# A change to a kernel

A Trainium2 kernel in raw Bass. Each change is traced through the code before it is run; then its result is given, and at the end why.

## The inputs

From the reference program:

~~~python
D_MODEL = 1024
BATCH = 1
SEQ = 512
DEPTH = 2
GRID_W = 64
CTX_LEN = 256
N_MIXERS = 2
N_A_LAYERS = (DEPTH + 1) // 2
N_B_LAYERS = DEPTH // 2
CHUNK = 64
EPS = 1e-6
N_MOD = 6
A_HEADS = 8
A_DK = D_MODEL // 16
A_DV = D_MODEL // 8
A_PROJ = 2 * A_HEADS * A_DK + 2 * A_HEADS * A_DV + 4 * A_HEADS
CONV_W = 5
B_HEADS = 8
B_DK = D_MODEL // B_HEADS
B_DV = D_MODEL // B_HEADS
B_PROJ = 2 * B_HEADS * B_DK + 2 * B_HEADS * B_DV
ROPE_BASE = 10000.0
N_EXPERTS = 16
EXPERT_FF = D_MODEL
CAPACITY_FACTOR = 2
DEPTH_2 = 1
MIX_WIDTH = D_MODEL
DA_HEADS = 4
DA_QK_DIM = 64
DA_V_DIM = 2 * DA_QK_DIM
DA_WIDTH = DA_HEADS * DA_V_DIM
GLA_HEADS = 4
GLA_V_DIM = 64
GLA_K_DIM = GLA_V_DIM // 2
GLA_WIDTH = GLA_HEADS * GLA_V_DIM
GLA_GATE_RANK = 16
GLA_GATE_NORM = 16.0
GLA_CHUNK = 64
POOL_WINDOWS = (2, 4, 8, 16)
POOL_GROUPS = 4
POOL_WIDTH = MIX_WIDTH - DA_WIDTH - GLA_WIDTH
POOL_GROUP_DIM = POOL_WIDTH // POOL_GROUPS
DA_Q_COLS = DA_HEADS * 2 * DA_QK_DIM
DA_V_COLS = DA_WIDTH
def setup_inputs(seed=0):
    out = dict(first_inputs(seed))
    for name, value in second_inputs(seed + 1).items():
        if name != "x":
            out[name + "_2"] = value
    return out
def setup_inputs(seed=0):
    import zlib
    import numpy as np
    out = dict(_drawn_inputs(seed))
    spreads = {}
    factors = {'norm_mix_g': 4.553,
     'norm_ffn_g': 4.888,
     'mlstm_conv_b': 8.0,
     'mlstm_igate_b': 8.0,
     'mlstm_head_norm_g': 5.833,
     'ret_group_norm_g': 8.0,
     'lambda_vecs_2': 5.166,
     'gla_gate_b_2': 5.596}
    for name, (base, spread) in spreads.items():
        noise = np.random.default_rng([zlib.crc32(name.encode()), seed]).standard_normal(out[name].shape)
        drawn = base * np.exp(spread * noise) if base else spread * noise
        out[name] = jnp.asarray(drawn.astype(out[name].dtype))
    for name, factor in factors.items():
        out[name] = (out[name] * factor).astype(out[name].dtype)
    return out
~~~

## The kernel

This version passes the check below. Parts that the changes do not touch are left out, as marked.

~~~python
from contextlib import ExitStack
import numpy as np
import concourse.bass as bass
from concourse import mybir
F32 = mybir.dt.float32
U32 = mybir.dt.uint32
ACT = mybir.ActivationFunctionType
ALU = mybir.AluOpType
AX_X = mybir.AxisListType.X
P = 128
D = 1024
KT = D // P
LAT, CTX = 512, 256
TOK = LAT + CTX
LT, CT = LAT // P, CTX // P
TT = LT + CT
# ... lines 17 to 20 left out
A_DK, DV = 64, 128
CONV_W = 5
EXPERTS = 16
CAP_LAT, CAP_CTX = 2 * LAT // EXPERTS, 2 * CTX // EXPERTS
GROUP = 32
# ... lines 26 to 44 left out
BOTH = ((0, LAT), (LAT, TOK))
LATENT = ((0, LAT),)
# ... lines 47 to 64 left out
class Steps:
    def __init__(self, eng, sem, at=0):
        self.eng, self.sem, self.at = eng, sem, at
    def __call__(self, ins):
        self.at += 1
        ins.then_inc(self.sem, 1)
        self.eng.wait_ge(self.sem, self.at)
class Kept:
    def __init__(self, nc, ctx):
        sb = lambda n, s: ctx.enter_context(nc.sbuf_tensor(n, s, F32))
        self.x = sb("x_feat", [P, KT, TOK])
        self.h = sb("h_feat", [P, KT, TOK])
        self.sumsq = sb("sumsq", [P, TOK])
        self.total = sb("total", [P, TT, 2])
        self.vec = sb("vec", [P, VEC_N, 1])
        self.mod = sb("mod", [P, DEPTH, 2, N_MOD * KT, 1])
        self.gain = sb("gain", [P, DEPTH, 2, 2, KT, 1])
        self.cond = sb("cond", [P, KT, 32])
        self.ident = sb("ident", [P, P])
        self.ones = sb("ones", [P, P])
    def col(self, name, n=0):
        return self.vec[:, VEC_AT[name] + n, :]
# ... lines 87 to 89 left out
def square_sums(ctx, nc, K, name, parts, ready, sq=None, pairs=False):
    if sq is None:
        sq = ctx.enter_context(nc.sbuf_tensor(f"{name}_sq", [P, 2, TOK], F32))
    def squares(act, sig, c=None):
# ... lines 94 to 104 left out
        step = Steps(pool, sig["sq_summed"])
# ... lines 106 to 117 left out
        for w, _, _ in layers:
# ... lines 119 to 121 left out
        self.sig = Signals(nc, name)
# ... lines 123 to 126 left out
        layer = max(n for n in range(len(self.layers)) if self.first[n] <= g)
# ... lines 128 to 131 left out
        _, kt, cols = self.layers[self.at]
        return self.slots[:, (self.first[self.at] + c) % self.SLOTS, 0:kt * cols].rearrange("p (k n) -> p k n", k=kt)
    def fill(self, sp, free, limit=None):
# ... lines 135 to 141 left out
    def wait(self, eng, c):
        g = self.first[self.at] + c
        eng.wait_ge(self.landed[g % self.SLOTS], 16 * (g // self.SLOTS + 1))
# ... lines 145 to 150 left out
        sb = lambda n, s: ctx.enter_context(nc.sbuf_tensor(f"{name}_{n}", s, F32))
        pb = lambda n, s: ctx.enter_context(nc.psum_tensor(f"{name}_{n}", s, F32))
        self.K, self.dram, self.sig, self.parts = K, dram, sig, parts
        self.w = sb("ada_w", [P, KT, D])
        self.row = sb("ada_row", [P, D // 4])
        self.ps, self.ps_t = pb("ada_ps", [P, 512]), pb("ada_pst", [P, 512])
    def products(self, pe, n, landed):
        sig = self.sig
# ... lines 159 to 173 left out
        sig, K = self.sig, self.K
        layer, part = self.parts[n]
        dve.wait_ge(sig["ada_turned"], n + 1)
        turned = self.ps_t[:, 0:2 * P].rearrange("p (b c r) -> p c b r", b=2, c=4)
        at = VEC_AT["ada_b"] + layer * 48 + part * KT
        bias = K.vec[:, at:at + KT, 0].rearrange("p (c b) -> p c b", b=2)
# ... lines 180 to 191 left out
class SideModulations(Modulations):
    PIECES = 4
    def __init__(self, nc, ctx, K, dram, sig, name, parts, room=None, blocks=None):
        sb = lambda n, s: ctx.enter_context(nc.sbuf_tensor(f"{name}_{n}", s, F32))
        self.K, self.dram, self.sig, self.parts = K, dram, sig, parts
        self.w = (sb("ada_w", [P, 2, D])[:] if room is None else room).rearrange("p q (c n) -> p q c n", c=4) \
            if blocks is None else blocks
        self.row = sb("ada_row", [P, D // 4])
        self.bank = bank = ctx.enter_context(nc.psum_tensor(f"{name}_ada_ps", [P, 512], F32))
        self.ps, self.ps_t = bank[:, 0:256], bank[:, 256:512]
# ... lines 202 to 204 left out
        layer, part = self.parts[m // self.PIECES]
# ... lines 206 to 208 left out
        sig = self.sig
# ... lines 210 to 230 left out
        self.K, self.dram, self.sig, self.rooms = K, dram, Signals(nc, "late"), (sixth, last)
# ... lines 232 to 238 left out
        self.row, self.ps, self.ps_t = row, bank[:, 0:256], bank[:, 256:512]
    def tensor(self, pe):
        sig = self.sig
        for n, (a, b) in enumerate(self.CUTS):
            pe.wait_ge(sig[f"landed_{n}"], 16)
            for k in range(a, b):
                for c in range(4):
                    mm = pe.matmul(self.ps[32 * c:32 * c + 32, :], self.K.cond[:, k], self.tile(k)[:, c * 256:(c + 1) * 256],
                                   start=(k == 0), stop=(k == KT - 1), skip_group_check=True)
        mm.then_inc(sig["product"], 1)
        pe.wait_ge(sig["row"], 1)
        for b in range(2):
            mm = pe.transpose(self.ps_t[:, b * P:(b + 1) * P], self.row[:, b * P:(b + 1) * P], self.K.ident[:])
        mm.then_inc(sig["turned"], 1)
    def keep_row(self, dve):
        dve.wait_ge(self.sig["product"], 1)
        dve.tensor_copy(self.row[:], self.ps).then_inc(self.sig["row"], 1)
    def finish(self, dve):
        K = self.K
        dve.wait_ge(self.sig["turned"], 1)
        turned = self.ps_t.rearrange("p (b c r) -> p c b r", b=2, c=4)
        bias = K.cols("ada_b", KT).rearrange("p (c b) -> p c b", b=2)
# ... lines 261 to 264 left out
    sig = Signals(nc, "first")
# ... lines 266 to 268 left out
        ps_c = ctx.enter_context(nc.psum_tensor("first_psc", [P, 512], F32))
        root = K.total[:, 0:TT, 0]
# ... lines 271 to 273 left out
            def _(sp):
                sp.dma_start(K.vec[:, :, 0], dram["vec"]).then_inc(sig["vec"], 16)
                for n, (a, b) in enumerate(halves):
                    sp.dma_start(K.x[:, a:b], dram["x"][:, a:b]).then_inc(sig[f"x_{n}"], 16)
                sp.dma_start(K.ident[:], dram["ident"]).then_inc(sig["ident"], 16)
                for n, (a, b) in enumerate(halves):
                    sp.dma_start(mods.w[:, a:b], dram["ada_w"][0, 1][:, a:b]).then_inc(sig[f"w_{n}"], 16)
                prefetch(sp)
            @block.scalar
            def _(act):
                act.wait_ge(sig["vec"], 16)
                act.wait_ge(sig["cleared"], 1)
                for r, who in enumerate(("c", "c_ctx")):
                    ins = act.activation(K.cond[:, :, r], K.cols(who, KT), ACT.Silu)
                ins.then_inc(sig["cond"], 1)
                for k in range(KT):
                    if k % 4 == 0:
                        act.wait_ge(sig[f"x_{k // 4}"], 16)
                    act.activation(K.h[:, k], K.x[:, k], ACT.Square).then_inc(sig["squared"], 1)
                act.wait_ge(sig["summed"], 1)
                act.activation(K.sumsq[:], ps_q[:, 0:TOK], ACT.Copy).then_inc(sig["kept"], 1)
                act.wait_ge(sig["columns"], 1)
                act.activation(root, ps_c[:, 0:TT], ACT.Sqrt, bias=K.col("eps"), scale=1.0 / (32 * D)).then_inc(sig["root"], 1)
            @block.gpsimd
            def _(pool):
                pool.memset(K.ones[:], 1.0).then_inc(sig["ones"], 1)
# ... lines 300 to 317 left out
            def _(dve):
                dve.memset(K.cond[:], 0.0).then_inc(sig["cleared"], 1)
                dve.wait_ge(sig["vec"], 16)
                dve.wait_ge(sig["root"], 1)
                dve.reciprocal(root, root)
                mods.evacuate(dve, 0)
    sig.release()
def dense(nc, K, dram, name, feed, rhs, segments, evacuate, by_token=0, engine="vector", beside=None, limit=None, between=None):
    _, kt, cols = feed.layers[feed.at]
    chunks = feed.chunks()
    per_chunk = by_token or cols // P
    sig = Signals(nc, name)
# ... lines 330 to 332 left out
        work = beside.get(which, (None, None))[when]
# ... lines 334 to 339 left out
        ps = ctx.enter_context(nc.psum_tensor(f"{name}_ps", [P, 2, 1024], F32))
        with nc.Block() as block:
            @block.sync
            def _(sp):
                other(sp, "sync", 0)
                feed.fill(sp, 0, limit)
                for c in range(chunks):
                    if feed.asked < (limit or feed.first[-1]):
                        sp.wait_ge(tile_done, (c + 1) * per_chunk)
                        feed.fill(sp, c + 1, limit)
                other(sp, "sync", 1)
            @block.gpsimd
            def _(pool):
                other(pool, "gpsimd", 0)
                other(pool, "gpsimd", 1)
# ... lines 355 to 391 left out
                def _(act):
                    other(act, "scalar", 0)
# ... lines 394 to 396 left out
                def _(dve):
                    other(dve, "vector", 0)
                    other(dve, "vector", 1)
    feed.done()
    sig.release()
def seven(nc, K, dram, name, feed, rhs, sums, evacuate, make=True, by_token=False, mods=(), room=None, on_scalar=None,
          after=None, beside=None, limit=None, norm=None):
    _, kt, cols = feed.layers[feed.at]
    pair = by_token or cols == P
    half, hk = rhs.shape[2] // 2, kt // 2
    width = cols if pair else cols // 2
    groups = feed.chunks() // (2 if pair else 1)
# ... lines 409 to 411 left out
    sig = Signals(nc, name)
# ... lines 413 to 429 left out
        S = ctx.enter_context(nc.sbuf_tensor(f"{name}_s", [P, 2, 3, hk, width], F32))
        keep = ctx.enter_context(nc.sbuf_tensor(f"{name}_keep", [P, 4, N], F32))
        first, fifth, U, V = (keep[:, n] for n in range(4))
        ps = ctx.enter_context(nc.psum_tensor(f"{name}_ps", [P, 7, 512], F32))
        side = SideModulations(nc, ctx, K, dram, sig, name, mods, room) if mods else None
        bank = lambda c, n: ps[:, 6 if n == 3 else 3 * (c % 2) + n, 0:N]
# ... lines 436 to 441 left out
            def _(sp):
                if "sync" in beside:
                    beside["sync"](sp, sig)
                feed.fill(sp, 0, limit)
                if side:
                    side.load(sp, 0)
                for c, (g, t) in enumerate(items):
                    for at in range(7):
                        m = piece_after.get((c, at))
                        if m is not None and m + 1 < 4 * len(mods):
                            side.load(sp, m + 1)
                    if t == per - 1 and feed.asked < (limit or feed.first[-1]):
                        sp.wait_ge(sig["product"], 7 * (c + 1))
                        feed.fill(sp, (g + 1) * (2 if pair else 1), limit)
            @block.gpsimd
            def _(pool):
                if "gpsimd" in beside:
                    beside["gpsimd"](pool, sig)
# ... lines 460 to 601 left out
    for room, n, half in rooms:
# ... lines 603 to 622 left out
class Norm:
    def __init__(self, K, segments, gain, shift, given=False, late=None):
        self.K, self.segments, self.gain, self.shift, self.given, self.late = K, segments, gain, shift, given, late
        self.tiles = segments[-1][1] // P
    def begin(self, nc, ctx, sig, name, ps, columns):
        self.sig, self.ps, self.columns = sig, ps, columns
        sb = lambda n, s: ctx.enter_context(nc.sbuf_tensor(f"{name}_{n}", s, F32))
        self.root = sb("norm_root", [P, TT])
        self.diag = self.K.sumsq[:].rearrange("p (t i) -> p t i", i=P)
    def wait(self, eng, k):
        eng.wait_ge(self.sig["normed"], k + 1)
    def tensor(self, pe):
        K, sig = self.K, self.sig
        if not self.given:
            for t in range(self.tiles):
                mm = pe.matmul(self.columns[:, t:t + 1], K.sumsq[:, t * P:(t + 1) * P], K.ones[:, 0:1], start=True, stop=True)
            mm.then_inc(sig["norm_summed"], 1)
        pe.wait_ge(sig["norm_diag"], 1)
        for a, b in self.segments:
            mm = pe.matmul(self.ps[:, a:b], K.ones[:], self.K.sumsq[:, a:b], start=True, stop=True)
        mm.then_inc(sig["norm_spread"], 1)
        if self.late:
            self.late.tensor(pe)
    def scalar(self, act, meanwhile=None):
        K, sig = self.K, self.sig
        if not self.given:
            act.wait_ge(sig["norm_summed"], 1)
            act.activation(self.root[:, 0:self.tiles], self.columns[:, 0:self.tiles], ACT.Sqrt, bias=K.col("eps"),
                           scale=1.0 / D).then_inc(sig["norm_root"], 1)
# ... lines 652 to 661 left out
    def vector(self, dve):
        K, sig, n = self.K, self.sig, self.tiles
        inverse = K.total[:, 0:n, 0]
# ... lines 665 to 672 left out
        for k in range(KT):
# ... lines 674 to 676 left out
            ins.then_inc(sig["scaled" if self.shift else "normed"], 1)
# ... lines 678 to 681 left out
class DoubleNorm:
    def __init__(self, K, once):
        self.K, self.once = K, once
    def begin(self, nc, ctx, sig, name, ps, columns):
        self.sig, self.ps = sig, ps
        sb = lambda n, s: ctx.enter_context(nc.sbuf_tensor(f"{name}_{n}", s, F32))
        self.mean, self.s, self.gains = sb("norm_mean", [P, LT]), sb("norm_s", [P, LT]), sb("norm_gains", [P, KT, 1])
        self.diag = sb("norm_diag", [P, 2, LT, P])
    def wait(self, eng, k):
        eng.wait_ge(self.sig["normed"], k + 1)
    def tensor(self, pe):
        for n in range(2):
            pe.wait_ge(self.sig["norm_diag"], n + 1)
            pe.matmul(self.ps[:, n * LAT:(n + 1) * LAT], self.K.ones[:], self.diag[:, n].rearrange("p t i -> p (t i)"),
                      start=True, stop=True).then_inc(self.sig["norm_spread"], 1)
    def scalar(self, act):
        K, sig = self.K, self.sig
        act.wait_ge(sig["norm_mean"], 1)
        act.activation(self.s[:], self.mean[:], ACT.Sqrt, bias=K.col("eps"), scale=1.0 / D).then_inc(sig["norm_root"], 1)
        act.wait_ge(sig["norm_spread"], 2)
        act.activation(self.once[:], self.ps[:, LAT:2 * LAT], ACT.Copy).then_inc(sig["once"], 1)
    def vector(self, dve):
        K, sig = self.K, self.sig
        step = Steps(dve, sig["norm_dve"])
        r = K.total[:, 0:LT, 0]
        spread = lambda col: (K.ident[:].unsqueeze(1).to_broadcast([P, LT, P]), col.unsqueeze(2).to_broadcast([P, LT, P]))
# ... lines 708 to 713 left out
        dve.tensor_tensor(self.diag[:, 0], *spread(self.s[:]), ALU.mult).then_inc(sig["norm_diag"], 1)
        dve.tensor_tensor(self.diag[:, 1], *spread(r), ALU.mult).then_inc(sig["norm_diag"], 1)
# ... lines 716 to 720 left out
def modulated_norm(K, layer, part, segments, given=False, late=None):
    return Norm(K, segments, lambda r, k: K.gain[:, layer, part, r, k, :],
                lambda r, k: K.mod[:, layer, r, 3 * part * KT + k, :], given, late)
# ... lines 724 to 743 left out
    steps(dve.tensor_tensor(out, s, y, ALU.subtract))
def log_sigmoid_on_scalar(act, sig, key, y):
    act.wait_ge(sig[key + "_abs"], 1)
# ... lines 747 to 768 stand in the diff
        pb = lambda n, s: ctx.enter_context(nc.psum_tensor(f"{name}_{n}", s, F32))
        ps_t = pb("pst", [P, 4, 512])
# ... lines 771 to 783 stand in the diff
                        sp.dma_start(by_rows("acc")[:, tt], zero[:]).then_inc(sig["zeroed"], 16)
                prefetch(sp)
                sp.wait_ge(sig["h_turned"], 2 * nt)
                prefetch_into_h(sp)
                if zero is not None:
# ... lines 789 to 882 stand in the diff
    both = nt == TT
    ns = CAP_LAT + (CAP_CTX if both else 0)
    G = ns // GROUP
    name = f"moe{layer}"
    streams = [(0, LT, 0, CAP_LAT)] + ([(LT, TT, CAP_LAT, ns)] if both else [])
    h_rows = dram[f"h_rows{layer}"]
    QUARTER = D // 4
    GATE, UP, DOWN = 0, 1, 2
    LAST, LATE = EXPERTS - 1, EXPERTS - 2
# ... lines 892 to 900 left out
    with ExitStack() as ctx:
        sb = lambda n, s, t=F32: ctx.enter_context(nc.sbuf_tensor(f"{name}_{n}", s, t))
        rows_id = sb("rows_id", [P, G, EXPERTS], U32)
        gates = sb("gates", [P, G, EXPERTS, 1])
        place = sb("place", [P, G, EXPERTS, 1])
        SLOTS = 12 if both else 14
        ring = sb("ring", [P, SLOTS, 2, D])
        sig = Signals(nc, name)
        flat_h = K.h[:].rearrange("p k t -> p (k t)")
        guests = [flat_h[:, n * 2 * D:(n + 1) * 2 * D].rearrange("p (m d) -> p m d", m=2) for n in range(3)]
        if not both:
            guests.append(K.x[:, :, LAT:TOK].rearrange("p (m q) c -> p m q c", m=2))
# ... lines 913 to 918 stand in the diff
            return ring[:, slot(n)] if slot(n) < SLOTS else guests[slot(n) - SLOTS]
        def has_landed(pe, n):
            pe.wait_ge(landed[slot(n)], 16 if n < AHEAD else 16 * ((n - AHEAD) // SLOTS + 2))
        def load_chunk(sp, n):
            chunk, to = dram[f"experts{layer}"][source[n]], home(n)
            if len(to.shape) == 4:
# ... lines 925 to 940 stand in the diff
            count = sbs("count", [P, LAT])
            alone_y = sbs("alone_y", [P, 2, G, QUARTER])
            last_y = alone_y[:, LAST % 2]
            onehot = sbs("onehot", [P, 2, G, LAT])
            sq = ring[:, 0:2].rearrange("p s m d -> p (s m d)").rearrange("p (n t) -> p n t", t=LAT)
            table = sbs("table", [P, 1])
            weigh = sbs("weigh", [P, KT, GROUP])
            ps = sub.enter_context(nc.psum_tensor(f"{name}_ps", [P, 8, 512], F32))
            sums_by_token = ps[:, 6, 0:GROUP * nt].rearrange("p (t n) -> p t n", n=GROUP)
            kept_sums = sbs("kept_sums", [P, len(streams) * P])
# ... lines 951 to 955 left out
            def product(pe, e, part, chunks=range(4), groups=range(G)):
                for c in chunks:
# ... lines 958 to 962 left out
                    for m in range(2):
                        k = 2 * c + m
                        for g in groups:
                            turned = hid_t[:, g] if part == DOWN else xs[:, e % 2, g]
# ... lines 967 to 972 left out
            units = [(r, dt) for r in range(len(streams)) for j in range(2) for dt in range(j, KT, 2)]
# ... lines 974 to 977 left out
            ROUND = len(units) // 4
            batches = [range(b, b + 4) for b in range(0, len(units), 4)]
            span = lambda u: (streams[units[u][0]][1] - streams[units[u][0]][0]) * P
            with nc.Block() as block:
                @block.sync
                def _(sp):
                    sp.dma_start(count[:], dram["count"]).then_inc(sig["count"], 16)
                    for n in range(AHEAD, len(source)):
                        last_user = n - AHEAD if n < AHEAD + SLOTS else n - SLOTS
                        sp.wait_ge(sig["w_used"], last_user + 1)
# ... lines 988 to 999 stand in the diff
                            pool.wait_ge(sig["added"], 16 * G * e)
                        acc = dram[f"acc{layer}"]
# ... lines 1002 to 1011 stand in the diff
                def _(pe):
                    def add_alone(e, batch):
                        at = ROUND * ALONE.index(e) + batch[0] // 4
                        if at >= 1:
                            pe.wait_ge(sig["alone_summed"], 4 * at)
                        if both:
                            for u in batch:
                                r, dt = units[u]
                                t0, t1, _, _ = streams[r]
# ... lines 1021 to 1025 left out
                    def spread_result(batch, result, which, place, begin, done):
                        r = units[batch[0]][0]
                        groups = range(streams[r][2] // GROUP, streams[r][3] // GROUP)
# ... lines 1029 to 1042 left out
                    def token_sums(batch):
                        for u in batch:
                            r, dt = units[u]
                            t0, t1, _, _ = streams[r]
# ... lines 1047 to 1055 left out
                    for e in range(LAST):
# ... lines 1057 to 1059 left out
                        if not both and e >= 1:
                            pe.wait_ge(sig["onehot"], G * e)
                            pe.wait_ge(sig["y"], e)
                            add_alone(e - 1, batches[0])
                        pe.wait_ge(sig["xs"], G + e + 1)
# ... lines 1065 to 1076 left out
                    pe.wait_ge(sig["onehot"], G * (2 if both else LAST))
                    pe.wait_ge(sig["y"], LAST)
                    pe.wait_ge(sig["silu"], EXPERTS)
                    add_alone(LATE, batches[0])
                    pe.wait_ge(sig["hid_t"], EXPERTS)
# ... lines 1082 to 1085 left out
                    pe.wait_ge(sig["onehot"], G * (2 if both else EXPERTS))
                    pe.wait_ge(sig["alone_summed"], len(units) * len(ALONE))
                    pe.wait_ge(sig["last_y"], len(streams))
# ... lines 1089 to 1099 left out
                def _(act):
# ... lines 1101 to 1109 left out
                    for e in range(LAST):
                        gate(e + 1)
                        if not both:
                            act.wait_ge(sig["w_used"], used_up(e, DOWN))
                            act.activation(alone_y[:, e % 2].rearrange("p g c -> p (g c)"), lat_ps(DOWN),
                                           ACT.Copy).then_inc(sig["y"], 1)
                    if both:
                        act.wait_ge(sig["added"], 16 * G * LATE)
# ... lines 1118 to 1120 left out
                    act.activation(last_y[:, 0:2].rearrange("p g c -> p (g c)"), lat_ps(DOWN), ACT.Copy).then_inc(sig["last_y"], 1)
                    for u, (r, dt) in enumerate(units):
                        t0, t1, _, _ = streams[r]
# ... lines 1124 to 1126 left out
                        act.activation(sq[:, u % 8, 0:span(u)], K.x[:, dt, t0 * P:t1 * P], ACT.Square).then_inc(sig["squared"], 1)
                    act.activation(table[:], K.col("eps"), ACT.Sqrt)
                    act.wait_ge(sig["sq_summed"], len(units))
# ... lines 1130 to 1135 left out
                    act.activation(K.total[:, 0:nt, 0], sums_by_token[:, :, 0], ACT.Sqrt, bias=K.col("eps"),
                                   scale=1.0 / D).then_inc(sig["root"], 1)
                @block.vector
                def _(dve):
# ... lines 1140 to 1143 left out
                    def add(u, where):
                        r, dt = units[u]
                        t0, t1, _, _ = streams[r]
                        xv = K.x[:, dt, t0 * P:t1 * P]
                        return dve.scalar_tensor_tensor(xv, ps[:, where, 0:span(u)], K.mod[:, layer, r, 5 * KT + dt, :], xv,
                                                        ALU.mult, ALU.add)
                    def add_alone(e, batch):
                        at = len(units) * ALONE.index(e)
                        if batch[0] == 0 and at:
                            dve.wait_ge(sig["alone_summed"], at)
# ... lines 1154 to 1165 stand in the diff
                                      rows[:].rearrange("p g c -> p (g c)")).then_inc(sig["xs"], 1)
                    turn_first()
                    dve.memset(weigh[:], 1.0).then_inc(sig["weigh"], 1)
                    if not both:
# ... lines 1170 to 1177 left out
                    for e in range(EXPERTS):
# ... lines 1179 to 1200 left out
                        elif e < LATE:
                            dve.wait_ge(sig["w_used"], used_up(e, DOWN))
                            if e >= 1:
                                dve.wait_ge(sig["added"], 16 * G * e)
# ... lines 1205 to 1213 left out
                    for u in range(len(units)):
                        dve.wait_ge(sig["turned"], u + 1)
                        if u == 0:
                            dve.wait_ge(sig["alone_summed"], len(units) * len(ALONE))
                        add(u, bank(u)).then_inc(sig["summed"], 1)
                    dve.wait_ge(sig["root"], 1)
# ... lines 1220 to 1223 left out
ORDER = ([4, 5, 0, 1, 2, 3], [5, 4, 3, 2, 1, 0])
def in_sequence(t, d, seg):
    rows = slice(32 * d, 32 * d + HEADS)
# ... lines 1227 to 1229 left out
def mlstm_gates(nc, ctx, K, dram, w, landed, gate_rows, gate_tok, v, chunks):
    R = 32 + HEADS
    sb = lambda n, s: ctx.enter_context(nc.sbuf_tensor(f"gates_{n}", s, F32))
# ... lines 1233 to 1236 left out
    ps = ctx.enter_context(nc.psum_tensor("gates_ps", [P, 1024], F32))
    ps_t = ctx.enter_context(nc.psum_tensor("gates_pst", [P, 2, 512], F32))
    turned = [ps_t[:, n, 0:m * TT * R].rearrange("p (u r) -> p u r", r=R) for n, m in ((0, 2), (1, 1))]
# ... lines 1240 to 1250 left out
        for n, u, rows in ((0, 0, gate_rows[:, 0]), (0, 1, gate_rows[:, 2]), (1, 0, weights[:, 1])):
# ... lines 1252 to 1263 left out
        step = Steps(dve, sig["dve"])
# ... lines 1265 to 1269 left out
        for kind, (t, bias) in enumerate(((ig, "ig_b"), (fg, "fg_b"))):
# ... lines 1271 to 1276 left out
        F, g, G = ya, yb, yc
# ... lines 1278 to 1297 left out
        dve.sem_inc(sig["rows"], 1)
# ... lines 1299 to 1330 left out
    top = dram["top_scratch"].tensor
# ... lines 1332 to 1335 left out
    sig = chunks["sig"]
# ... lines 1337 to 1339 left out
        ins = dve.tensor_tensor(e, e, chunks["mask"][:, d].unsqueeze(1).to_broadcast([P, TT, P]), ALU.add)
# ... lines 1341 to 1825 left out
                def _(sp):
                    for t, n in ((later, "later"), (sooner, "sooner"), (once, "once"), (ctx_f, "ctx_f"), (ctx_b, "ctx_b")):
                        sp.dma_start(t, dram[n]).then_inc(sig["tables"], 16)
                    for m in range(2 * HEADS):
                        side.load(sp, m)
# ... lines 1831 to 1968 left out
def hybrid_mixers(nc, K, dram, feed, f, v, mixed, T, sig):
    H, C, PAD = DA_HEADS, GLA_CHUNK, 16
    N, W, NB = LAT // C, GLA_HEADS * GLA_DV, 5 * P
    units = [(h, i) for h in range(H) for i in (range(LT) if h < H - 1 else reversed(range(LT)))]
    NUM = len(units)
# ... lines 1974 to 1998 left out
            def _(sp):
                sp.wait_ge(sig["by_dist"], 1)
                sp.dma_start(dram["bias_scratch"], T["by_dist"]).then_inc(sig["stored"], 16)
                sp.wait_ge(sig["stored"], 16)
                for h in range(H):
                    src = bass.AP(dram["bias_scratch"].tensor, h * NB, [[1, P], [1, LAT]])
                    sp.dma_start(T["slanted"][:, h], src).then_inc(sig[f"slanted_{h}"], 16)
                feed.fill(sp, 0)
                for c in range(3):
                    if feed.asked < feed.first[-1]:
                        sp.wait_ge(sig["hv"], LT * (c + 1))
                        feed.fill(sp, c + 1)
# ... lines 2011 to 2545 left out
def constants():
# ... lines 2547 to 2555 left out
    where = np.where(p[:, None] < 64, (t // 64)[None, :], (t % 64)[None, :]).astype(f)
# ... lines 2557 to 2580 left out
    out["heads"] = (p[:, None] // GLA_DK == np.arange(256)[None, :] // GLA_DV).astype(f)
    r, upper = p % 32, (p >= 64).astype(int)
    spread = np.zeros((P, 4, 32), f)
    back = np.zeros((P, 3, P), f)
    spread[p, 0, upper] = spread[p, 1, 2 + upper] = spread[p, 3, 1 + upper] = 1.0 / 64
    spread[:, 2, 0] = 1.0 / 128
    back[:, 0] = (r == 0)[:, None]
# ... lines 2588 to 2593 stand in the diff
    out["share"] = share
    return out
def by_channel(v):
# ... lines 2597 to 2655 left out
def kernel(**inputs):
# ... lines 2657 to 2661 left out
    for layer in range(DEPTH):
        for n in ("h_rows", "acc") if layer == 0 else ("h_rows",):
            dram[f"{n}{layer}"] = nc.dram_tensor(f"{n}{layer}", (4 * (TOK if layer == 0 else LAT), D // 4), F32).ap()
# ... lines 2665 to 2672 left out
~~~

## The check

Each version is built for the chip and then run in the instruction-level simulator with its race detector on. The run must end, and the outputs must be finite and agree with the reference within bounds. A version can fail by a data race, a semaphore race, a deadlock, NaN or inf, wrong values, a read of memory that it has not written, or a refusal by the build. The simulator fills memory that was never written with NaN and refuses most reads of bytes that still belong to an earlier tile.

## Change 1, to the kernel above

~~~diff
--- before.py
+++ after.py
@@ -747,22 +747,30 @@
     act.activation(y, y, ACT.Exp, scale=-1.0).then_inc(sig[key + "_exp"], 1)
     act.wait_ge(sig[key + "_exp"], 1)
     act.activation(y, y, ACT.Ln, bias=1.0).then_inc(sig[key + "_log"], 1)
-def route(nc, K, dram, layer, nt, streams, router, router_landed, ids, norm, prefetch, prefetch_into_h):
+COPIES, HELD = 4, 6
+def route(nc, K, dram, layer, nt, streams, router, router_landed, sorting, sorting_landed, ids, shift_rows, first_gather,
+          prefetch, prefetch_into_h):
     name = f"route{layer}"
     T = nt * P
     sig = Signals(nc, name)
     with ExitStack() as ctx:
         sb = lambda n, s, t=F32: ctx.enter_context(nc.sbuf_tensor(f"{name}_{n}", s, t))
         logits_t = sb("logits_t", [EXPERTS, T])
+        scaled = sb("scaled", [P, len(streams), KT, EXPERTS])
+        offset = sb("offset", [EXPERTS, 2])
         aff = sb("aff", [P, nt, EXPERTS])
-        top, total = sb("top", [P, nt]), sb("total", [P, nt])
-        R = EXPERTS if len(streams) == 1 else 32 + EXPERTS
+        root, top, total = sb("root", [P, nt]), sb("top", [P, nt]), sb("total", [P, nt])
+        copies = [(t1 - t0, COPIES) if r == 0 else (t1 - t0, COPIES // 2) for r, (t0, t1, _, _) in enumerate(streams)]
+        first_row = [EXPERTS * sum(n for _, n in copies[:r]) for r in range(len(copies) + 1)]
+        R = first_row[-1]
+        G = sum(n for _, n in copies) // 2
         shares = sb("shares", [P, LT, R])
         work = sb("work", [R, LAT])
-        best = sb("best", [R, CAP_LAT])
-        found = sb("found", [R, CAP_LAT], U32)
-        place = sb("place", [R, CAP_LAT])
-        lists = sb("lists", [R, 2, 2, 4, GROUP])
+        best, keys = sb("best", [R, 2 * 8]), sb("keys", [R, 8])
+        found = sb("found", [R, 2 * 8], U32)
+        place = sb("place", [R, 2 * 8])
+        lists = sb("lists", [R, 2, 4, 2, 2 * 8])
+        held, low, own = (sorting[0:R, a:b] for a, b in ((0, HELD), (HELD, HELD + 2), (HELD + 2, HELD + 2 + G * EXPERTS)))
         h_tok = sb("h_tok", [P, nt, D])
         zero = sb("zero", [P, D]) if len(streams) == 2 else None
         table = sb("table", [P, 1])
@@ -771,13 +779,21 @@
         ps_l = pb("psl", [P, 512])
         ps_a = pb("psa", [P, 1024])
         by_tok = ps_l[:, 0:nt * EXPERTS].rearrange("p (t e) -> p t e", e=EXPERTS)
-        turned = ps_l[:, 0:4 * R].rearrange("p (n g e) -> p n g e", g=2, e=R)
+        turned = ps_l[:, 0:2 * G * EXPERTS].rearrange("p (n g e) -> p n g e", n=2, e=EXPERTS)
+        offsets = ps_l[:, 96:96 + EXPERTS * len(streams)].rearrange("p (r e) -> p r e", e=EXPERTS)
+        columns = ps_l[:, 128:128 + nt]
+        offset_ps = ps_l[0:EXPERTS, 136:136 + len(streams)]
+        rows_ps = ps_a[:, 512:512 + 256 * len(streams)].rearrange("p (r n) -> p r n", r=len(streams))
         by_rows = lambda n: dram[n + str(layer)].rearrange("(t p a) c -> p t (a c)", p=P, a=4)
-        homes = [(slice(0, 2), slice(0, 2), slice(0, EXPERTS)), (slice(2, 3), slice(0, 1), slice(32, 32 + EXPERTS))][:len(streams)]
-        norm.begin(nc, ctx, sig, name, ps_t[:, 0:2].rearrange("p b n -> p (b n)"), ps_l)
-        with nc.Block() as block:
+        homes = (slice(0, 2), slice(2, 3))[:len(streams)]
+        stream_of = lambda tt: 0 if tt < LT else 1
+        shift = lambda r, k: K.mod[:, layer, r, 3 * KT + k, :]
+        units = [(tt, half) for tt in range(nt) for half in range(2)]
+        with nc.Block(no_gpsimd_drain=True) as block:
             @block.sync
             def _(sp):
+                sp.dma_start(router[:], dram["router"][layer]).then_inc(router_landed, 16)
+                sp.dma_start(sorting[:], dram["sorting"]).then_inc(sorting_landed, 16)
                 if zero is not None:
                     sp.wait_ge(sig["zero"], 1)
                     for tt in range(nt):
@@ -789,94 +805,147 @@
                     sp.wait_ge(sig["zeroed"], 16 * nt)
             @block.tensor
             def _(pe):
-                norm.tensor(pe)
+                for tt in range(nt):
+                    mm = pe.matmul(columns[:, tt:tt + 1], K.sumsq[:, tt * P:(tt + 1) * P], K.ones[:, 0:1], start=True, stop=True)
+                mm.then_inc(sig["columns"], 1)
                 pe.wait_ge(router_landed, 16)
+                for r in range(len(streams)):
+                    for k in range(KT):
+                        mm = pe.matmul(offset_ps[:, r:r + 1], router[:, k], shift(r, k), start=(k == 0), stop=(k == KT - 1))
+                mm.then_inc(sig["offset"], 1)
+                pe.wait_ge(sig["scaled"], len(streams))
                 for k in range(KT):
-                    norm.wait(pe, k)
                     for g in range(nt // 2):
-                        mm = pe.matmul(ps_a[32 * g:32 * g + EXPERTS, 0:2 * P], router[:, k], K.h[:, k, 2 * g * P:2 * (g + 1) * P],
-                                       start=(k == 0), stop=(k == KT - 1))
+                        mm = pe.matmul(ps_a[32 * g:32 * g + EXPERTS, 0:2 * P], scaled[:, stream_of(2 * g), k],
+                                       K.x[:, k, 2 * g * P:2 * (g + 1) * P], start=(k == 0), stop=(k == KT - 1))
                 mm.then_inc(sig["logits"], 1)
-                def turn_h(u):
-                    if u >= 4:
-                        pe.wait_ge(sig["h_copied"], u - 3)
-                    for q in range(4):
-                        k = (u % 2) * 4 + q
-                        mm = pe.transpose(ps_t[:, u % 4, q * P:(q + 1) * P],
-                                          K.h[:, k, (u // 2) * P:(u // 2 + 1) * P], K.ident[:])
-                    mm.then_inc(sig["h_turned"], 1)
-                turn_h(0)
-                turn_h(1)
+                pe.wait_ge(sig["offset_out"], 1)
+                for r in range(len(streams)):
+                    mm = pe.matmul(offsets[:, r], offset[:, r:r + 1].to_broadcast([EXPERTS, P]), K.ident[0:EXPERTS, 0:EXPERTS],
+                                   start=True, stop=True)
                 pe.wait_ge(sig["logits_out"], 1)
                 for tt in range(nt):
                     mm = pe.transpose(by_tok[:, tt], logits_t[:, tt * P:(tt + 1) * P], K.ident[0:EXPERTS, 0:EXPERTS])
                 mm.then_inc(sig["by_tok"], 1)
-                for u in range(2, 2 * nt):
-                    turn_h(u)
+                for r in range(len(streams)):
+                    for k in range(KT):
+                        q, half = k // 2, k % 2
+                        mm = pe.matmul(rows_ps[32 * q:32 * q + 32, r, half * P:(half + 1) * P], shift(r, k).to_broadcast([P, 32]),
+                                       K.ident[:], start=True, stop=True)
+                mm.then_inc(sig["rows"], 1)
+                def turn_h(u):
+                    tt, half = units[u]
+                    pe.wait_ge(sig["gained"], 4 * half + 4)
+                    if u >= 4:
+                        pe.wait_ge(sig["h_copied"], u - 3)
+                    for q in range(4):
+                        mm = pe.transpose(ps_t[:, u % 4, q * P:(q + 1) * P],
+                                          K.h[:, 4 * half + q, tt * P:(tt + 1) * P], K.ident[:])
+                    mm.then_inc(sig["h_turned"], 1)
+                turn_h(0)
                 pe.wait_ge(sig["aff"], 1)
                 for tt in range(LT):
                     mm = pe.transpose(ps_a[0:R, tt * P:(tt + 1) * P], shares[:, tt], K.ident[:])
                 mm.then_inc(sig["aff_turned"], 1)
-                pe.wait_ge(sig["lists"], 2)
+                for u in range(1, 2 * nt):
+                    turn_h(u)
                 for n in range(2):
-                    for g in range(2):
-                        mm = pe.transpose(turned[:, n, g], lists[:, n, g].rearrange("e q t -> e (q t)"), K.ident[0:R, 0:R])
-                mm.then_inc(sig["turned"], 1)
+                    pe.wait_ge(sig["lists"], n + 1)
+                    mm = pe.matmul(turned[:, n].rearrange("p g e -> p (g e)"),
+                                   lists[:, n].rearrange("e q h t -> e (q h t)"), own, start=True, stop=True)
+                    mm.then_inc(sig["turned"], 1)
             @block.scalar
             def _(act):
-                norm.scalar(act, lambda: act.activation(table[:], K.col("eps"), ACT.Exp))
-                for u in range(2 * nt):
-                    act.wait_ge(sig["h_turned"], u + 1)
-                    act.activation(h_tok[:, u // 2, (u % 2) * 512:(u % 2 + 1) * 512], ps_t[:, u % 4],
-                                   ACT.Copy).then_inc(sig["h_copied"], 1)
-                    if u % 2:
-                        act.wait_ge(sig["h_copied"], u + 1)
-                        act.dma_start(by_rows("h_rows")[:, u // 2], h_tok[:, u // 2]).then_inc(sig["h_stored"], 16)
-                    if u == 2:
+                def gain(k):
+                    for r, (t0, t1, _, _) in enumerate(streams):
+                        ins = act.activation(K.h[:, k, t0 * P:t1 * P], K.x[:, k, t0 * P:t1 * P], ACT.Copy,
+                                             scale=K.gain[:, layer, 1, r, k, :])
+                    ins.then_inc(sig["gained"], 1)
+                act.wait_ge(sig["columns"], 1)
+                act.activation(root[:], columns, ACT.Sqrt, bias=K.col("eps"), scale=1.0 / D).then_inc(sig["root"], 1)
+                act.activation(table[:], K.col("eps"), ACT.Exp)
+                for k in range(KT):
+                    gain(k)
+                    if k == 3:
                         act.wait_ge(sig["shifted"], 1)
                         act.activation(aff[:], aff[:], ACT.Exp).then_inc(sig["exp"], 1)
-                act.wait_ge(sig["h_stored"], 16 * nt)
+                act.wait_ge(sig["inverse"], 1)
+                for u, (tt, half) in enumerate(units):
+                    act.wait_ge(sig["h_turned"], u + 1)
+                    act.activation(h_tok[:, tt, half * 512:(half + 1) * 512], ps_t[:, u % 4], ACT.Copy,
+                                   scale=root[:, tt:tt + 1]).then_inc(sig["h_copied"], 1)
+                    if half:
+                        act.wait_ge(sig["h_copied"], u + 1)
+                        act.dma_start(by_rows("h_rows")[:, tt], h_tok[:, tt]).then_inc(sig["h_stored"], 16)
+            @block.gpsimd
+            def _(pool):
+                pool.wait_ge(sig["h_stored"], 16 * nt)
+                pool.wait_ge(sig["ids"], len(streams))
+                first_gather(pool)
             @block.vector
             def _(dve):
                 step = Steps(dve, sig["dve"])
                 if zero is not None:
                     dve.memset(zero[:], 0.0).then_inc(sig["zero"], 1)
                 dve.memset(shares[:], -1.0).then_inc(sig["shares_clear"], 1)
-                norm.vector(dve)
+                dve.wait_ge(router_landed, 16)
+                for r in range(len(streams)):
+                    dve.tensor_tensor(scaled[:, r], router[:], K.gain[:, layer, 1, r].to_broadcast([P, KT, EXPERTS]),
+                                      ALU.mult).then_inc(sig["scaled"], 1)
+                dve.wait_ge(sig["root"], 1)
+                dve.reciprocal(root[:], root[:]).then_inc(sig["inverse"], 1)
+                dve.wait_ge(sig["offset"], 1)
+                dve.tensor_copy(offset[:, 0:len(streams)], offset_ps).then_inc(sig["offset_out"], 1)
                 dve.wait_ge(sig["logits"], 1)
                 for g in range(nt // 2):
                     ins = dve.tensor_copy(logits_t[:, 2 * g * P:2 * (g + 1) * P], ps_a[32 * g:32 * g + EXPERTS, 0:2 * P])
                 ins.then_inc(sig["logits_out"], 1)
                 dve.wait_ge(sig["by_tok"], 1)
-                step(dve.tensor_reduce(top[:], by_tok, AX_X, ALU.max))
-                dve.tensor_tensor(aff[:], by_tok, top[:].unsqueeze(2).to_broadcast([P, nt, EXPERTS]),
+                dve.wait_ge(sig["inverse"], 1)
+                step(dve.tensor_tensor(aff[:], by_tok, root[:].unsqueeze(2).to_broadcast([P, nt, EXPERTS]), ALU.mult))
+                for r, (t0, t1, _, _) in enumerate(streams):
+                    ins = dve.tensor_tensor(aff[:, t0:t1], aff[:, t0:t1],
+                                            offsets[:, r].unsqueeze(1).to_broadcast([P, t1 - t0, EXPERTS]), ALU.add)
+                step(ins)
+                step(dve.tensor_reduce(top[:], aff[:], AX_X, ALU.max))
+                dve.tensor_tensor(aff[:], aff[:], top[:].unsqueeze(2).to_broadcast([P, nt, EXPERTS]),
                                   ALU.subtract).then_inc(sig["shifted"], 1)
                 dve.wait_ge(sig["exp"], 1)
                 step(dve.tensor_reduce(total[:], aff[:], AX_X, ALU.add))
                 step(dve.reciprocal(total[:], total[:]))
                 dve.wait_ge(sig["shares_clear"], 1)
                 for r, (t0, t1, _, _) in enumerate(streams):
-                    ins = dve.tensor_tensor(shares[:, 0:t1 - t0, 32 * r:32 * r + EXPERTS], aff[:, t0:t1],
-                                            total[:, t0:t1].unsqueeze(2).to_broadcast([P, t1 - t0, EXPERTS]), ALU.mult)
+                    n, g = copies[r]
+                    ins = dve.tensor_tensor(shares[:, 0:n, first_row[r]:first_row[r + 1]].rearrange("p t (g e) -> p t g e", g=g),
+                                            aff[:, t0:t1].unsqueeze(2).to_broadcast([P, n, g, EXPERTS]),
+                                            total[:, t0:t1].unsqueeze(2).unsqueeze(3).to_broadcast([P, n, g, EXPERTS]), ALU.mult)
                 ins.then_inc(sig["aff"], 1)
+                dve.wait_ge(sig["rows"], 1)
+                dve.tensor_copy(shift_rows[:], rows_ps)
                 dve.wait_ge(sig["aff_turned"], 1)
                 step(dve.tensor_copy(work[:], ps_a[0:R, 0:LAT]))
-                for s in range(0, CAP_LAT, 8):
-                    step(dve.max(best[:, s:s + 8], work[:]))
-                    step(dve.max_index(found[:, s:s + 8], best[:, s:s + 8], work[:]))
-                    if s + 8 < CAP_LAT:
-                        step(dve.match_replace(work[:], best[:, s:s + 8], work[:], -1.0))
-                four = lambda row: (row[:].rearrange("e (g t) -> e g t", t=GROUP).unsqueeze(2)
-                                    .to_broadcast([R, 2, 4, GROUP]))
-                dve.tensor_copy(lists[:, 1], four(best)).then_inc(sig["lists"], 1)
+                dve.wait_ge(sorting_landed, 16)
+                for r in range(HELD):
+                    step(dve.max(best[:, 0:8], work[:]))
+                    step(dve.tensor_scalar(keys[:], best[:, 0:8], held[:, r:r + 1], None, ALU.max))
+                    step(dve.match_replace(work[:], keys[:], work[:], -1.0))
+                step(dve.max(best[:, 0:8], work[:]))
+                step(dve.max_index(found[:, 0:8], best[:, 0:8], work[:]))
+                step(dve.match_replace(work[:], best[:, 0:8], work[:], -1.0))
+                step(dve.max(best[:, 8:16], work[:]))
+                step(dve.max_index(found[:, 8:16], best[:, 8:16], work[:]))
+                spread = lambda row: row[:].unsqueeze(1).unsqueeze(1).to_broadcast([R, 4, 2, 16])
+                mine = low.unsqueeze(1).unsqueeze(3).to_broadcast([R, 4, 2, 16])
                 step(dve.tensor_copy(place[:], found[:]))
-                dve.tensor_copy(lists[:, 0], four(place)).then_inc(sig["lists"], 1)
+                dve.tensor_tensor(lists[:, 0], spread(place), mine, ALU.mult).then_inc(sig["lists"], 1)
+                dve.tensor_tensor(lists[:, 1], spread(best), mine, ALU.mult).then_inc(sig["lists"], 1)
                 dve.wait_ge(sig["turned"], 1)
-                for r, (groups, g, e) in enumerate(homes):
-                    dve.tensor_scalar(ids["rows"][:, groups], turned[:, 0, g, e], 4.0, K.col("quarter", r), ALU.mult, ALU.add)
-                for groups, g, e in homes:
-                    dve.tensor_copy(ids["place"][:, groups, :, 0], turned[:, 0, g, e])
-                    dve.tensor_copy(ids["gates"][:, groups, :, 0], turned[:, 1, g, e])
+                for r, groups in enumerate(homes):
+                    dve.tensor_scalar(ids["rows"][:, groups], turned[:, 0, groups], 4.0, K.col("quarter", r), ALU.mult,
+                                      ALU.add).then_inc(sig["ids"], 1)
+                dve.tensor_copy(ids["place"][:, :, :, 0], turned[:, 0])
+                dve.wait_ge(sig["turned"], 2)
+                dve.tensor_copy(ids["gates"][:, :, :, 0], turned[:, 1])
     sig.release()
 def experts_stage(nc, K, dram, layer, segments):
     nt = LT if len(segments) == 1 else TT
@@ -913,6 +982,7 @@
         AHEAD = SLOTS + len(guests)
         landed = [sig[f"w_landed_{s}"] for s in range(AHEAD)]
         router = sb("router", [P, KT, EXPERTS])
+        sorting = sb("sorting", [96, HELD + 2 + 3 * EXPERTS])
         def slot(n):
             return n if n < AHEAD else (n - AHEAD) % SLOTS
         def home(n):
@@ -925,16 +995,22 @@
                 to, chunk = to.rearrange("p m q c -> p (m q) c"), chunk.rearrange("p m (q c) -> p (m q) c", q=4)
             sp.dma_start(to, chunk).then_inc(landed[slot(n)], 16)
         def first_expert(sp):
-            sp.dma_start(router[:], dram["router"][layer]).then_inc(sig["router"], 16)
             for n in range(SLOTS):
                 load_chunk(sp, n)
-        route(nc, K, dram, layer, nt, streams, router, sig["router"],
+        rows = sb("rows", [P, G, QUARTER])
+        shift_rows = sb("shift_rows", [P, len(streams), QUARTER])
+        def gather(pool, e):
+            for g in range(G):
+                landing = sig[f"first_rows_{g}"] if e == 0 else sig["gathered"]
+                pool.indirect_dma_start(out=rows[:, g], out_offset=None, in_=h_rows,
+                                        in_offset=bass.IndirectOffsetOnAxis(rows_id[:, g, e:e + 1], 0)
+                                        ).then_inc(landing, 16)
+        route(nc, K, dram, layer, nt, streams, router, sig["router"], sorting, sig["sorting"],
               {"rows": rows_id, "gates": gates, "place": place},
-              modulated_norm(K, layer, 1, segments), first_expert,
+              shift_rows, lambda pool: gather(pool, 0), first_expert,
               lambda sp: [load_chunk(sp, n) for n in range(SLOTS, AHEAD)])
         with ExitStack() as sub:
             sbs = lambda n, s: sub.enter_context(nc.sbuf_tensor(f"{name}_{n}", s, F32))
-            rows = sbs("rows", [P, G, QUARTER])
             xs = sbs("xs", [P, 2, G, QUARTER])
             silu, hid, hid_t = sbs("silu", [P, G, QUARTER]), sbs("hid", [P, G, QUARTER]), sbs("hid_t", [P, G, QUARTER])
             y = sbs("y", [P, G, QUARTER])
@@ -988,12 +1064,6 @@
                         load_chunk(sp, n)
                 @block.gpsimd
                 def _(pool):
-                    def gather(e):
-                        for g in range(G):
-                            landing = sig[f"first_rows_{g}"] if e == 0 else sig["gathered"]
-                            pool.indirect_dma_start(out=rows[:, g], out_offset=None, in_=h_rows,
-                                                    in_offset=bass.IndirectOffsetOnAxis(rows_id[:, g, e:e + 1], 0)
-                                                    ).then_inc(landing, 16)
                     def add_up(e):
                         pool.wait_ge(sig["y"], e + 1)
                         if e >= 1:
@@ -1002,10 +1072,9 @@
                         for g in range(G):
                             pool.indirect_dma_start(out=acc, out_offset=bass.IndirectOffsetOnAxis(rows_id[:, g, e:e + 1], 0),
                                                     in_=y[:, g], in_offset=None, compute_op=ALU.add).then_inc(sig["added"], 16)
-                    gather(0)
                     for e in range(LAST):
                         pool.wait_ge(sig["xs"], G + e)
-                        gather(e + 1)
+                        gather(pool, e + 1)
                         if both and e >= 1:
                             add_up(e - 1)
                 @block.tensor
@@ -1154,12 +1223,19 @@
                         for u in batch:
                             dve.wait_ge(sig["alone_turned"], at + u + 1)
                             add(u, room(u)).then_inc(sig["alone_summed"], 1)
+                    step = Steps(dve, sig["shifted"])
+                    def shift_and_wait(to, by):
+                        step(dve.tensor_tensor(to, to, by, ALU.add))
                     def turn_first():
                         for g in range(G):
                             dve.wait_ge(sig[f"first_rows_{g}"], 16)
+                            shift_and_wait(rows[:, g], shift_rows[:, g // 2])
                             dve.transpose(xs[:, 0, g], rows[:, g]).then_inc(sig["xs"], 1)
                     def turn_rows(e):
                         dve.wait_ge(sig["gathered"], 16 * G * e)
+                        shift_and_wait(rows[:, 0:2], shift_rows[:, 0:1].to_broadcast([P, 2, QUARTER]))
+                        if both:
+                            shift_and_wait(rows[:, 2], shift_rows[:, 1])
                         if e >= 2:
                             dve.wait_ge(sig["w_used"], used_up(e - 2, UP))
                         dve.transpose(xs[:, e % 2].rearrange("p g c -> p (g c)"),
@@ -2588,6 +2664,13 @@
     back[:, 1] = r[:, None] == 1 + upper[None, :]
     back[:, 2] = r[:, None] == 2 + upper[None, :]
     out["spread"], out["back"] = spread, back
+    row = np.arange(96)
+    copy, e = np.where(row < 64, row, row - 64) // EXPERTS, row % EXPERTS
+    sorting = np.zeros((96, HELD + 2 + 3 * EXPERTS), f)
+    sorting[:, 0:HELD] = np.where(np.arange(HELD)[None, :] >= 2 * copy[:, None], 2.0, -1.0)
+    sorting[row, HELD + copy % 2] = 1.0
+    sorting[row, HELD + 2 + EXPERTS * np.where(row < 64, copy // 2, 2) + e] = 1.0
+    out["sorting"] = sorting
     share = np.zeros((P, 2, LAT), f)
     for g, win in enumerate(POOL_WINDOWS):
         share[64 * (g % 2):64 * (g % 2) + 64, g // 2] = 1.0 / np.minimum(t + 1, win)
~~~

### Trace

1. Hunks in order.
 - `route` signature and allocation: `norm` goes; `scaled`, `offset`, `root`, `keys`, `sorting` views and R = 96 or 64 rows come in.
 - PSUM views: `ps_l` (one 2 KiB bank) now holds `by_tok`/`turned` 0:96, `offsets` 96:128, `columns` 128:134, `offset_ps` 136:138. `rows_ps` is `ps_a` 512:1024.
 - Block gets `no_gpsimd_drain=True`; sync loads router and sorting.
 - Tensor, scalar, gpsimd and vector bodies are rewritten; the shift moves to after the gather.
 - `experts_stage`: `sorting`, `rows`, `shift_rows` and `gather` are hoisted, and gather 0 goes into `route`.
 - Vector in the experts adds `shift_rows`. `constants` adds `sorting`.

2. Are the row counts right? With both streams, copies = [(4,4),(2,2)], first_row = [0,64,96], R = 96, G = 3. With one stream, R = 64, G = 2. `constants` gives rows 0..63 copy = row//16 and rows 64..95 copy = (row-64)//16, matching `shares[... first_row[r]:first_row[r+1]]` split as (g e). These agree.

3. Does each copy find its own 16? `held[:, r]` is 2.0 where r >= 2*copy, else -1. Copy 0: six rounds with keys 2.0, which match no share, so nothing is removed. Copy 1: rounds 0 and 1 remove 16. Copy 3: six rounds remove 48. Then two rounds of 8 give ranks 48..63. Context copies 0 and 1 give 32. Unused context columns stay -1.0 from the memset, and only 32 of 256 real values are taken. The selection holds.

4. Does the matmul place them? `lists[:, n]` is [R,4,2,16], value times `low` (one-hot of copy%2). `own` is one-hot in (group, expert). For a given g, e, h exactly one row contributes, so out[(q h t),(g e)] is that value, with slot h*16+t in 0..31. Group 2 belongs to rows 64..95. `homes` reads groups 0:2 and 2:3. Correct.

5. Is the algebra of the norm kept? Logits are `scaled`·x, where scaled = router*gain, times inverse root, plus router·shift via `offsets`. The broadcast of `offset` against a 16 by 16 identity gives offset[e] on all partitions. Stored rows are gain*x*root. `rows_ps[32q:32q+32, r, half*P:...]` holds shift feature 128*(2q+half)+n, and the gathered quarter q sits on partitions 32q..32q+31. `shift_rows[:, g // 2]` gives stream 0,0,1. Values hold.

6. Can the waits cycle? PE needs `columns` (own), router, `scaled`, `offset_out`, `logits_out`; DVE supplies these after `root` from ACT. ACT runs gains 0..3, then waits `shifted`. PE's `turn_h(0)` needs gained >= 4, already given. `shifted` needs `by_tok`, issued before `turn_h(0)`. `aff` follows `exp`. For u = 1, gained >= 8 follows exp. u = 4 needs h_copied 1; u = 11 needs 8. Lists come after. There is no cycle.

7. Removed waits: `act.wait_ge(sig["h_stored"], 16 * nt)` is gone from ACT, but `pool.wait_ge(sig["h_stored"], 16 * nt)` waits for the full total before the gather, so the sum over all stores is complete. `ids` reaches 2 (or 1) after both `rows` writes. The gather lands on semaphores of the outer `sig`, and `turn_first` waits 16 on each. `rows` and `rows_id` outlive `route`. The missing drain therefore exposes no freed buffer in the printed lines.

8. Do the gathers and shifts in the experts collide? Gather e+1 waits `xs` at G+e, incremented by the transpose after the shift. For e = 0 that is G, all three transposes. Each shift is followed by a Steps wait before the transpose. Ordered.

9. Sort chain: `max`, `tensor_scalar`, `match_replace` each go through `step`; `found` and `place` too. `lists` is fully written before PE reads it. `sorting_landed` is waited by DVE, and PE's read of `own` follows `lists`, hence follows that wait. No unwritten byte appears.

10. Are operands legal? `tensor_tensor` with [P,n,g,E] uses three free dims. `by_tok` and `offsets` are each the only PSUM input of their instruction. ACT Copy with `scale` as a [P,1] operand: the ScalarE page allows pointer scale, with no exception printed for Copy. Space: `route` loses norm buffers, and `rows` (3 KiB) moves out of `sub`; the total cannot be formed.

11. Now the shared bank `ps_l`. The Trainium skill's PSUM page says two engines on one bank and quadrant at once collide even at disjoint columns, so order is needed by bank. First case: ACT reads `columns` after `sig["columns"]`. PE next waits only `router_landed`, then writes `offset_ps = ps_l[0:EXPERTS, 136:...]`, quadrant 0 of the same bank. Is `root` waited by PE first? No line before those 16 matmuls does so. `scaled` comes later, and DVE's `root` wait guards only `offset_out`. The ACT read and these writes are unordered.

12. Second case: PE writes `turned[:, 0]`, increments `turned` to 1, waits `lists` 2, writes `turned[:, 1]`. DVE has already issued both lists, then waits `turned` 1 and reads `turned[:, 0]`. Columns 0:48 and 48:96 are one bank, all quadrants. Nothing holds PE's second matmul until DVE's reads finish. The earlier version waited `lists` 2 and incremented after all transposes, so this overlap is new.

13. Other bank pairs: DVE's `offset_ps` copy precedes PE's `offsets` through `offset_out`. `rows_ps` is the second bank of `ps_a`, while `aff_turned` is the first. `by_tok` reads end before `turned` is written, through `lists`. These close.

14. Weighing: arithmetic, waits and indices hold. Two unordered same-bank accesses remain, the ACT read of `columns` against PE's offset products being met first. Their bytes are disjoint, so a detector that compares only bytes would let them through. The forecast is a PSUM bank conflict, with considerable doubt.

Verdict before the run: it fails with a data race (chance of passing: 48 in 100).

### Result

The version failed with a data race.

~~~text
PsumBankConflict: PSUM bank conflict (core 0): Activation READ(route0_psl) and the earlier PE WRITE(route0_psl) both use PSUM bank 4, partitions 0-31, and nothing orders them: the earlier instruction is PE instruction #1291 and engine Activation is only synchronized with PE instructions through #1280.
Prior Instruction I-3661 :  PE Matmult out=[dt.float32@route0_psl_set+137:[[512, 16], [1, 1]]] in=[dt.float32@mod_set+74:[[192, 128], [1, 1]], dt.float32@moe0_router_set+32:[[128, 128], [1, 16]]] start_tensor_calc=False stop_tensor_calc=False tile_size=(128, 32) tile_position=(0, 0) 
Current Instruction I-3798 : ACT Activation wait:S[route0_columns]>=1 out=[dt.float32@route0_root_set:[[6, 128], [1, 6]]] in=[dt.float32@route0_psl_set+128:[[512, 128], [1, 6]], dt.float32@vec_set+513:[[516, 128], [1, 1]], 0.0009765625, 0] func=ActivationFunctionType.Sqrt  update:S[route0_root]++1
~~~

## Trying a fix

Step 11 found it: Activation's READ of `route0_psl` at +128 (`columns`) meets PE's `offset_ps` WRITE at +137, bank 4, partitions 0-31; Activation knows PE only through #1280, not #1291. PE must wait for `root`. Step 12's overlap of the `turned` halves needs separate banks.

~~~diff
--- before.py
+++ after.py
@@ -780,5 +780,5 @@
         ps_a = pb("psa", [P, 1024])
         by_tok = ps_l[:, 0:nt * EXPERTS].rearrange("p (t e) -> p t e", e=EXPERTS)
-        turned = ps_l[:, 0:2 * G * EXPERTS].rearrange("p (n g e) -> p n g e", n=2, e=EXPERTS)
+        turned = [bank[:, 0:G * EXPERTS].rearrange("p (g e) -> p g e", e=EXPERTS) for bank in (ps_l, ps_a)]
         offsets = ps_l[:, 96:96 + EXPERTS * len(streams)].rearrange("p (r e) -> p r e", e=EXPERTS)
         columns = ps_l[:, 128:128 + nt]
@@ -810,4 +810,5 @@
                 mm.then_inc(sig["columns"], 1)
                 pe.wait_ge(router_landed, 16)
+                pe.wait_ge(sig["root"], 1)
                 for r in range(len(streams)):
                     for k in range(KT):
@@ -852,5 +853,5 @@
                 for n in range(2):
                     pe.wait_ge(sig["lists"], n + 1)
-                    mm = pe.matmul(turned[:, n].rearrange("p g e -> p (g e)"),
+                    mm = pe.matmul(turned[n].rearrange("p g e -> p (g e)"),
                                    lists[:, n].rearrange("e q h t -> e (q h t)"), own, start=True, stop=True)
                     mm.then_inc(sig["turned"], 1)
@@ -942,9 +943,9 @@
                 dve.wait_ge(sig["turned"], 1)
                 for r, groups in enumerate(homes):
-                    dve.tensor_scalar(ids["rows"][:, groups], turned[:, 0, groups], 4.0, K.col("quarter", r), ALU.mult,
+                    dve.tensor_scalar(ids["rows"][:, groups], turned[0][:, groups], 4.0, K.col("quarter", r), ALU.mult,
                                       ALU.add).then_inc(sig["ids"], 1)
-                dve.tensor_copy(ids["place"][:, :, :, 0], turned[:, 0])
+                dve.tensor_copy(ids["place"][:, :, :, 0], turned[0])
                 dve.wait_ge(sig["turned"], 2)
-                dve.tensor_copy(ids["gates"][:, :, :, 0], turned[:, 1])
+                dve.tensor_copy(ids["gates"][:, :, :, 0], turned[1])
     sig.release()
 def experts_stage(nc, K, dram, layer, segments):
~~~

The Activation read increments `root` and depends only on `columns`, so the new PE wait closes the reported pair without a cycle. `turned[1]` takes the first bank of `ps_a`, whose last read, the copy into `work`, precedes `lists`; `rows_ps` lies in the other bank. No space is added. What remains is a fault in the experts stage or the missing drain, hidden until now, partly behind left-out lines. Chance of passing: 77 in 100.

The patched version passed the check.

The run confirms that with both changes of the patch, the wait for `root` and the split of `turned`, the check passes; the patched version was not run on a chip. The wait for `root` cures the reported fault and gives up the overlap of the offset products with ACT's Sqrt. "PE must wait" and "needs separate banks" are too strong: a bank of its own for `columns`, or a PE wait for DVE's `turned` reads, would also do. Neither change was tested alone.

## Why change 1 failed

The deciding rule comes from the PSUM page of the Trainium skill and agrees with the message: two engines on the same bank and 32-partition quadrant collide, even at disjoint columns. In the earlier kernel, PE waited for `norm_diag` after the columns, and its next write to `ps_l` came only after `logits_out`. The DVE lines behind `norm_diag` are left out, so that protection is likely.

On a chip. That page measures `PSUM_COLLISION` and wrong read data, so the run would end with that error, and `root` could be wrong, if the two overlapped in time.

The trace in hindsight. Step 11 decided it, naming the exact pair and the missing wait.

Step 6 is false in "DVE supplies these after `root` from ACT": DVE increments `scaled` before `dve.wait_ge(sig["root"], 1)`.

Step 11's "guards only `offset_out`" is false: that wait stands before all later DVE work, `logits_out` included. It still comes too late for the offset products.

Step 9 is false in "`lists` is fully written before PE reads it": PE's first product waits only for `lists` 1, so `lists[:, 1]` may still be unwritten. That product reads only `lists[:, 0]`, so no unwritten byte is read.

Step 12's second fault, in `turned`, was reached by no run. The patched version lacks it: `turned` is now a list over `ps_l` and the first bank of `ps_a`.

The first result settles step 14's doubt: between two engines in PSUM, the checker goes by bank and partitions, not by bytes.

To carry over. When a change packs several small PSUM results into one bank, check that any two accesses by different engines to that bank and quadrant, reads and writes alike, are ordered, directly or through a chain of waits, even where the columns are disjoint. Here the pair was an Activation read and the next TensorE write.
